# A change to a kernel

A Trainium2 kernel in raw Bass for eight cores. Each change is traced through the code before it is run; then its result is given, and at the end why.

## The inputs

From the reference program:

~~~python
D_MODEL = 2048
BATCH = 2
SEQ = 4096
DEPTH = 2
DEC_BATCH = 16
DEC_SEQ = 16
PAST_LEN = 2048
CHUNK = 64
N_MIXERS = 2
N_CONV_LAYERS = (DEPTH + 1) // 2
N_ATTN_LAYERS = DEPTH // 2
CONV_WIDTH = 31
CONV_STATE = CONV_WIDTH - 1
HEAD_DIM = 64
N_HEADS = D_MODEL // HEAD_DIM
N_KV_HEADS = N_HEADS // 8
GROUP = N_HEADS // N_KV_HEADS
QKV_DIM = (N_HEADS + 2 * N_KV_HEADS) * HEAD_DIM
WINDOW = 128
WIN_CHUNKS = WINDOW // CHUNK
BAND = WINDOW + CHUNK
N_BUCKETS = 32
MAX_DISTANCE = 128
D_FF = -(-8 * D_MODEL // (3 * 256)) * 256
EPS = 1e-6
kernel_name = "streaming_conformer_swa_sink_hybrid_step"
def setup_inputs(seed: int = 0) -> dict:
    key = jax.random.key(seed)
    ks = jax.random.split(key, 32)
    def nrm(k, shape, scale):
        return jax.random.normal(k, shape, jnp.float32) * scale
    D = D_MODEL
    return {
        "x_prompt": nrm(ks[0], (BATCH, SEQ, D), 1.0),
        "x_sample": nrm(ks[1], (DEC_BATCH, DEC_SEQ, D), 1.0),
        "c_prompt": nrm(ks[2], (BATCH, D), 1.0),
        "c_sample": nrm(ks[3], (DEC_BATCH, D), 1.0),
        "state_conv": nrm(ks[4], (N_CONV_LAYERS, DEC_BATCH, CONV_STATE, D), 0.5),
        "cache_win_k": nrm(ks[5], (N_ATTN_LAYERS, DEC_BATCH, WINDOW, N_KV_HEADS, HEAD_DIM), 1.0),
        "cache_win_v": nrm(ks[6], (N_ATTN_LAYERS, DEC_BATCH, WINDOW, N_KV_HEADS, HEAD_DIM), 1.0),
        "w_mod": nrm(ks[7], (DEPTH, D, 6 * D), 0.5 * D ** -0.5),
        "b_mod": nrm(ks[8], (DEPTH, 6 * D), 0.02),
        "norm_mix": 1.0 + nrm(ks[9], (DEPTH, D), 0.02),
        "norm_ffn": 1.0 + nrm(ks[10], (DEPTH, D), 0.02),
        "w_pw1": nrm(ks[11], (N_CONV_LAYERS, D, 2 * D), D ** -0.5),
        "b_pw1": nrm(ks[12], (N_CONV_LAYERS, 2 * D), 0.02),
        "w_dw": nrm(ks[13], (N_CONV_LAYERS, CONV_WIDTH, D), CONV_WIDTH ** -0.5),
        "b_dw": nrm(ks[14], (N_CONV_LAYERS, D), 0.02),
        "conv_ln_g": 1.0 + nrm(ks[15], (N_CONV_LAYERS, D), 0.02),
        "conv_ln_b": nrm(ks[16], (N_CONV_LAYERS, D), 0.02),
        "w_pw2": nrm(ks[17], (N_CONV_LAYERS, D, D), D ** -0.5),
        "b_pw2": nrm(ks[18], (N_CONV_LAYERS, D), 0.02),
        "w_qkv": nrm(ks[19], (N_ATTN_LAYERS, D, QKV_DIM), D ** -0.5),
        "b_qkv": nrm(ks[20], (N_ATTN_LAYERS, QKV_DIM), 0.02),
        "w_o": nrm(ks[21], (N_ATTN_LAYERS, N_HEADS * HEAD_DIM, D), (N_HEADS * HEAD_DIM) ** -0.5),
        "b_o": nrm(ks[22], (N_ATTN_LAYERS, D), 0.02),
        "attn_sinks": nrm(ks[23], (N_ATTN_LAYERS, N_HEADS), 1.0),
        "rel_bias_table": nrm(ks[24], (N_HEADS, N_BUCKETS), 0.5),
        "w_gu": nrm(ks[25], (DEPTH, D, 2 * D_FF), D ** -0.5),
        "w_down": nrm(ks[26], (DEPTH, D_FF, D), D_FF ** -0.5),
        "norm_out": 1.0 + nrm(ks[27], (D,), 0.02),
    }
~~~

## The kernel

This version passes the check below. Parts that the changes do not touch are left out, as marked.

~~~python
import numpy as np
import concourse.bass as bass
import concourse.mybir as mybir
from concourse.bass_utils import run_bass_kernel_spmd
from contextlib import ExitStack
F32 = mybir.dt.float32
BF16 = mybir.dt.bfloat16
U8 = mybir.dt.uint8
AF = mybir.ActivationFunctionType
ALU = mybir.AluOpType
D = 2048
KC = 16
# ... lines 13 to 15 left out
NCORES = 8
# ... lines 17 to 22 left out
NSLOT = 34
# ... lines 24 to 54 left out
def ffn_schedule(li):
# ... lines 56 to 59 left out
    out += [("gu", 0), ("gu", 1)]
    for j in range(2, GSIZE[0]):
        out.append(("gu", j))
        if mods:
            out.append(mods.pop(0))
    for G in range(1, 6):
        for j in range(first[G], first[G + 1]):
            out.append(("gu", j))
# ... lines 68 to 85 left out
MODS_OF = []
for _n in (0, 0, 0, 0, 2, 2, 2, 2, 2, 2, 2, 2, 2, 2, 2, 2):
    MODS_OF.append(_m[:_n])
    _m = _m[_n:]
MODQ = [(0, b) for b in MODS0 + [b for ms in MODS_OF for b in ms] + list(range(40, 48))] + [(1, b) for b in range(48)]
MOD_AT = {q: i + 1 for i, q in enumerate(MODQ)}
VECQ = [(li, b // 8) for li, b in MODQ if b % 8 == 7]
VEC_AT = {q: i + 1 for i, q in enumerate(VECQ)}
GU_AT = {}
for _li in range(2):
    _q = [(0, 0), (0, 1), (1, 0), (1, 1), (0, 2), (1, 2)] + [(j, t) for j in range(2, NFF) for t in range(3)]
    for _i, (_j, _t) in enumerate(_q):
# ... lines 98 to 101 left out
def count_items():
    pw2 = [(("pw2", n, t), head_bank(n, t)) for t in range(3) for n in range(8)]
    pw2 += [(("pw2", 2 * b + h, t), x % 4) for x, (b, h, t) in enumerate(PW2_REST)]
    wo = [(("wo", 2 * b + h, t), x % 4) for x, (b, h, t) in enumerate(WO_ITEMS)]
    ffn = []
    for li in range(2):
        q = [(G, 4 * b + h, t) for G in range(5) for b in range(4) for h in range(4) for t in range(3)]
        f = [((li, G, n, t), 5 + x % 3) for x, (G, n, t) in enumerate(q)]
        f += [((li, 5, n, t), G5B[(16 * t + n) % 6]) for t in range(3) for n in range(16)]
        ffn.append(f)
    at, bank_of, before, last = {}, {}, {}, {}
    k = 0
    for name, items in (("pw2", pw2), ("ffn0", ffn[0]), ("wo", wo), ("ffn1", ffn[1])):
        had = {}
        for key, bank in items:
            k += 1
            at[key], bank_of[key], before[key] = k, bank, had.get(bank)
            had[bank] = k
        last[name] = had
    return at, bank_of, before, last
# ... lines 122 to 126 left out
          [("wo", 2 * b + h, t) for b, h, t in WO_ITEMS],
          [(1, 5, n, t) for t in range(3) for n in range(16)]]
XB_ITEMS = [("pw2", n, t) for t in range(3) for n in range(8)] + [("pw2", 2 * b + h, t) for b, h, t in PW2_REST]
# ... lines 130 to 135 stand in the diff
BEHIND.update({c: [c - 1] for c in range(7, 15)})
CHUNK0_A, CHUNK0_G = [0, 1, 3], [4, 5, 2]
def glu_done(m):
    return ("glu_r" if m < 3 * NRAW else "glu"), m + 1
def sig_done(m):
    return ("sig_r" if m < 3 * NRAW else "sig"), m + 1
def bias_done(c):
    return c // 2 + 1 if c < NHELD else c - NHELD + 3
# ... lines 144 to 167 left out
for _s in range(NSTEP):
    for _h in range(2):
# ... lines 170 to 176 stand in the diff
           "s_mm", "p_turn", "pv_mm", "o_turn"]
ACT_SEMS = ["silu_c", "n0_sq", "n0_std", "sig", "sig_r", "conv_out", "z_sq", "ln_std", "ln_silu", "n_sq", "n_std", "hb_act",
            "silu", "kv_out", "q_out", "exp", "pt_act", "o_out"]
DVE_SEMS = ["consts", "ident", "chain", "h0", "vec_read", "mod_free", "mod_vec", "scale", "shift", "g_bias", "glu", "glu_r", "dg", "z_copy", "ln_rstd", "ln_sub",
            "ln_mul", "res", "n_rstd", "t1", "smp", "act", "vt_out", "att_init", "s_bias", "pt_dve", "o_norm", "gate_b", "y_out"]
POOL_SEMS = ["hb_pool", "vs_ones", "sink", "x_bias"]
def build_nc():
    nc = bass.Bass("TRN2", target_bir_lowering=False)
    dt_in = lambda n, s: nc.dram_tensor(n, list(s), F32, kind="ExternalInput").ap()
# ... lines 186 to 195 left out
    wcv = dt_in("wcv", (128, KC, 4 * NSLOT))
# ... lines 197 to 214 left out
    with es:
# ... lines 216 to 219 left out
        RING = sb("RING", (128, 4, 4096), BF16)
# ... lines 221 to 257 left out
        W4 = carve(UBraw, 27648, (128, KC, 4 * NSLOT), F32)
        Xf = X[:].rearrange("p c t -> p (c t)")
        raw = lambda c, w_, lo, hi: Xf[:, 2 * NH * c + NH * w_ + lo:2 * NH * c + NH * w_ + hi]
        slot = lambda s: RING[:, s, :] if s < 4 else Xf[:, 10752 + 2048 * (s - 4):10752 + 2048 * (s - 3)].bitcast(BF16)
# ... lines 262 to 291 left out
        sem = {n: es.enter_context(nc.semaphore(n)) for n in DMA_SEMS + PE_SEMS + ACT_SEMS + DVE_SEMS + POOL_SEMS}
        te, ve, se, ge, sy = nc.tensor, nc.vector, nc.scalar, nc.gpsimd, nc.sync
# ... lines 294 to 304 left out
        def load_next(name, src, s, done):
            nslot[s] += 1
            place[name], landed[name], freed[name] = len(plan), (f"slot{s}", 16 * nslot[s]), in_slot[s]
            plan.append((name, src, s))
            in_slot[s] = done
        def plan_ring():
            def early(b, s):
                load_next(f"mod0_{b}", wmod[b], s, ("mod", MOD_AT[0, b]))
            def held(c, s):
                load_next(f"pw1_{c}", wpw1[c], s, ("bias_mm", c + 1) if c < NHELD else ("glu_mm", 3 * c + 3))
            for b in range(8, 12):
                early(b, b - 8)
            held(0, 0)
            for b, s in ((12, 1), (13, 2), (14, 3), (15, 1)):
                early(b, s)
            held(1, 2)
            early(0, 4)
            early(1, 5)
            held(2, 3)
# ... lines 324 to 332 stand in the diff
                    q.append((f"pw1_{c}", wpw1[c], ("glu_mm", 3 * c + 3)))
                for b in MODS_OF[c]:
                    q.append((f"mod0_{b}", wmod[b], ("mod", MOD_AT[0, b])))
            for b in range(8):
                last = ITEM_AT["pw2", 3, 2] if b < 2 else ITEM_AT["pw2", 2 * b + 1, 2]
                q.append((f"pw2_{b}", wpw2[b], ("item_mm", last)))
                if b in (4, 5):
                    q.append((f"mod0_{36 + b}", wmod[36 + b], ("mod", MOD_AT[0, 36 + b])))
            def ffn_loads(li):
                for it in SCHED[li]:
                    if it[0] == "gu":
                        q.append((f"gu{li}_{it[1]}", wgu[44 * li + it[1]], ("up_mm", GU_AT[li, it[1], 2])))
# ... lines 345 to 352 left out
            for i, (name, src, done) in enumerate(q):
# ... lines 354 to 365 left out
            for i, (name, src, done) in enumerate(q):
# ... lines 367 to 369 left out
        def ring(name):
            _, src, s = plan[place[name]]
            a, b = src.shape[1], src.shape[2]
            return slot(s)[:, 0:a * b].rearrange("p (a b) -> p a b", b=b)
# ... lines 374 to 400 left out
        def tensor_program():
            mm = te.matmul
            now = {"mod": 0, "flushed": 0, "q": 0}
# ... lines 404 to 414 left out
            def vec_read(x):
                return (sem["mod_free"], (x + 1) // 8) if x % 8 == 7 else (sem["vec_read"], x + 1 - x // 8)
            def vec_block(v, i):
                name = f"mod0_{8 * v + i}"
                te.wait_ge(sem[landed[name][0]], landed[name][1])
                x = i if v else 8 + i
                if x >= 2:
                    te.wait_ge(*vec_read(x - 2))
                wv = slot(plan[place[name]][2]).rearrange("p (k j m) -> p k j m", j=4, m=64)
                for k in range(KC):
                    for j in range(4):
                        m = mm(PS[6 + i % 2][32 * j:32 * j + 32, 64 * i:64 * i + 64], lhsT=SCT[:, k, :], rhs=wv[:, k, j, :], start=k == 0, stop=k == KC - 1,
                               tile_position=(0, 32 * j))
                m.then_inc(sem["mod"], 1)
            def warm(bi, count):
                for _ in range(count):
                    mm(PS[bi][:, 0:512], lhsT=ONESB[:], rhs=SCT[:].rearrange("p k r -> p (k r)"), start=True, stop=True)
            te.wait_ge(sem["silu_c"], 1)
            te.wait_ge(sem["ident"], 1)
            for c in range(KC):
                te.wait_ge(sem["n0_sq"], c + 1)
                for ti, (a, b_) in enumerate(tiles0):
                    i = mm(PS[ti][:, 0:b_ - a], lhsT=ONESB[:], rhs=SQ0[:, c % 2, a:b_], start=c == 0, stop=c == KC - 1)
                i.then_inc(sem["n0_sum"], 1)
            def chunk0(k):
                te.wait_ge(sem["h0"], k + 1)
                w = ring("pw1_0")
                for q, ti in enumerate(ORD0):
                    a, b_ = tiles0[ti]
# ... lines 444 to 447 left out
            for i in range(4):
                vec_block(1, i)
# ... lines 450 to 452 left out
            for i in range(4, 8):
                vec_block(1, i)
                chunk0(2 * i - 2)
# ... lines 456 to 462 stand in the diff
                    warm(3, WARM_AT[c])
                te.wait_ge(sem[f"up{c % 2}"], 64 * (c // 2 + 1))
                te.wait_ge(sem["dg"], c + 1)
                dgv = DG[:, c % 2, :].rearrange("p (s m) -> p s m", m=32)
                upv = UP[:, c % 2, :].rearrange("p (g b) -> p g b", b=NBLK)
                for po in range(4):
                    bi = 3 + po % 2
                    if 4 * c + po >= 2:
                        te.wait_ge(sem["conv_out"], 4 * c + po - 1)
                    last = len(CSLOTS[po]) - 1
                    for i, (b, s) in enumerate(CSLOTS[po]):
                        for g in range(4):
                            m = mm(PS[bi][32 * g:32 * g + 32, 0:312], lhsT=dgv[:, NSLOT * g + s, :], rhs=upv[:, g, 8 + b:320 + b],
                                   start=i == 0, stop=i == last, tile_position=(0, 32 * g))
                    m.then_inc(sem["conv_mm"], 1)
            def zstats(c):
# ... lines 479 to 482 left out
                for (bi, src) in ((5, ZB), (6, ZSQ)):
                    for j in range(4):
# ... lines 485 to 497 stand in the diff
                        if c == NHELD:
                            te.wait_ge(sem["shift"], 1)
                    n, kk = b_ - a, 3 * c + q
                    te.wait_ge(sem["glu"], kk - 1)
                    for k in range(KC):
                        mm(PS[kk % 2][:, 0:n], lhsT=w[:, k, 0:128], rhs=HB[:, k, a:b_], start=k == 0, stop=k == KC - 1)
                    te.wait_ge(sem["sig"], kk)
                    for k in range(KC):
                        i = mm(PS[2][:, 0:n], lhsT=w[:, k, 128:256], rhs=HB[:, k, a:b_], start=k == 0, stop=k == KC - 1)
                    i.then_inc(sem["glu_mm"], 1)
# ... lines 508 to 519 stand in the diff
                    mod_block(0, b, 7)
                for z in BEHIND.get(c, []):
                    conv(z)
            def held_bias(c):
                w = ring(f"pw1_{c}")
                for w_ in range(2):
                    o = 6 * (c % 2) + 3 * w_
                    for k in range(KC):
                        i = mm(PS[3 + c // 2][:, o:o + 3], lhsT=w[:, k, 128 * w_:128 * w_ + 128], rhs=HB[:, k, NH:NH + 3], start=k == 0, stop=k == KC - 1)
                i.then_inc(sem["bias_mm"], 1)
            chunk(1)
            vec_block(0, 0)
            vec_block(0, 1)
            chunk(2)
            vec_block(0, 2)
            vec_block(0, 3)
# ... lines 536 to 550 stand in the diff
            te.wait_ge(sem["conv_out"], 63)
            warm(3, 6)
            zstats(15)
            warm(3, 17)
            te.wait_ge(sem["ln_rstd"], 1)
            te.wait_ge(sem["ld_sel"], 16)
# ... lines 557 to 565 left out
            def sums(v, upto):
                while now["flushed"] < 48 * v + upto:
                    i = now["flushed"] - 48 * v
                    t = NITEMS[v][i][-1]
                    mine = [x for x, key in enumerate(NITEMS[v]) if key[-1] == t]
                    n = CN[NLAY[v]][t]
                    if v in (1, 3) and i == mine[0]:
                        if t == 0:
                            te.wait_ge(sem["res"], ITEM_LAST[f"ffn{v // 2}"][5])
# ... lines 575 to 581 left out
                    now["flushed"] += 1
            for b in range(3):
                te.wait_ge(sem[landed[f"pw2_{b}"][0]], landed[f"pw2_{b}"][1])
            warm(HEADB[3], 7)
            made = 0
            for t in range(3):
                wide = 6 if t < 2 else 4
                for n in range(wide):
                    if ITEM_BEFORE["pw2", n, t]:
                        te.wait_ge(sem["res"], ITEM_BEFORE["pw2", n, t])
                    if t > 0 and n == 0:
                        warm(HEADB[0], 8)
                if t == 0:
                    te.wait_ge(sem["mod_free"], VEC_AT[0, 3])
                for k in range(KC):
# ... lines 597 to 602 left out
                    if k >= 3 and k % 2 == 1:
                        sums(0, max(now["flushed"], made - (8 - (k - 1) // 2)))
                sums(0, made)
                made += wide - 1
                for n in range(wide, 8):
# ... lines 608 to 610 left out
                    te.wait_ge(sem["res"], ITEM_BEFORE["pw2", n, t])
# ... lines 612 to 615 left out
                    sums(0, now["flushed"] + 1)
                    made += 1
                made += 1
            def projection(wname, v, items, parts_of):
                for x, (b, h, t) in enumerate(items):
# ... lines 621 to 624 left out
                    if ITEM_BEFORE[key]:
                        te.wait_ge(sem["res"], ITEM_BEFORE[key])
# ... lines 627 to 632 left out
                    if v == 0 and (b, h, t) in ((4, 1, 2), (5, 1, 2)):
                        if b == 4:
                            te.wait_ge(sem["res"], ITEM_AT["pw2", 5, 1])
                        mod_block(0, 36 + b, 7)
                    sums(v, 48 - len(items) + max(0, x - 1))
            projection("pw2", 0, PW2_REST, lambda t: [(0, TN[t], rhs0)])
            def ffn(li):
# ... lines 640 to 646 stand in the diff
                        te.wait_ge(sem[landed[f"gu{li}_{j}"][0]], landed[f"gu{li}_{j}"][1])
                    w = ring(f"gu{li}_{j}")
                    n = CN[lay][t]
                    if x >= 2:
                        te.wait_ge(sem["silu"], g - 2)
                    else:
                        te.wait_ge(sem["res"], before[i])
                    if j == 0 and t == 2:
                        te.wait_ge(sem["smp"], 6 * norm_in + 6)
                    for k in range(KC):
                        if j == 0:
                            name, val = hb_count(norm_in, t, k)
# ... lines 659 to 668 stand in the diff
                        te.wait_ge(sem["res"], before[2 + i])
# ... lines 670 to 675 stand in the diff
                    w = ring(f"dn{li}_{G}_{n // 4}")
                    if n == 0:
                        te.wait_ge(sem["act"], GU_AT[li, FIRST[G + 1] - 1, t])
                    if ITEM_BEFORE[key]:
                        te.wait_ge(sem["res"], ITEM_BEFORE[key])
# ... lines 681 to 688 left out
                gu(0, 0, lambda: sums(norm_in, 48))
                gu(0, 1)
                gu(1, 0)
                gu(1, 1)
                gu(0, 2)
                gu(1, 2)
                for it in SCHED[li][2:]:
                    if it[0] == "gu":
                        te.wait_ge(sem[landed[f"gu{li}_{it[1]}"][0]], landed[f"gu{li}_{it[1]}"][1])
                        for t in range(3):
                            gu(it[1], t)
# ... lines 700 to 721 left out
            def kv_group(which, gp, t):
# ... lines 723 to 729 left out
                else:
                    te.wait_ge(sem["res"], ITEM_LAST["ffn0"][kx])
# ... lines 732 to 751 left out
            def q_products(count):
                for _ in range(count):
                    x, k = now["q"] // KC, now["q"] % KC
                    if x == 48:
                        return
                    now["q"] += 1
                    n, t = x // 3, x % 3
                    b, N = n // 2, CN[1][t]
                    if k == 0:
                        if x % 6 == 0:
                            te.wait_ge(sem[landed[f"q_{b}"][0]], landed[f"q_{b}"][1])
                        if x >= 2:
                            te.wait_ge(sem["q_out"], x - 1)
                    i = mm(PS[x % 2][:, 0:N], lhsT=ring(f"q_{b}")[:, k, 128 * (n % 2):128 * (n % 2) + 128], rhs=hv(k, 1, t),
                           start=k == 0, stop=k == KC - 1)
                    if k == KC - 1:
                        i.then_inc(sem["q_mm"], 1)
            te.wait_ge(sem["kv_out"], 12)
            q_products(16)
            for x in range(11):
                bi = 2 + x % 2
                te.wait_ge(*((sem["vt_out"], x - 1) if x >= 2 else (sem["res"], ITEM_LAST["ffn0"][bi])))
                for gp in range(2):
                    if x < 9:
                        i = mm(PS[bi][:, 128 * gp:128 * gp + 128], lhsT=VN[:, gp, 128 * x:128 * x + 128], rhs=IDB[:], start=True, stop=True)
                    else:
                        s = x - 9
                        i = mm(PS[bi][0:16, 128 * gp:128 * gp + 128], lhsT=VN[:, gp, 1152 + 16 * s:1168 + 16 * s], rhs=IDB[:],
# ... lines 780 to 786 stand in the diff
                kind, x, i, q = ASTEPS[s]
                nq = 6 * (x if kind == "p" else 4 * x + 3) + 6
                if i == 0:
                    te.wait_ge(sem["q_out"], nq)
# ... lines 791 to 847 left out
            for s in range(NSTEP + 6):
# ... lines 849 to 852 left out
                q_products(6)
# ... lines 854 to 857 left out
                q_products(6)
# ... lines 859 to 863 left out
        def vector_program():
            tt, stt, copy = ve.tensor_tensor, ve.scalar_tensor_tensor, ve.tensor_copy
            now = {"chain": 0, "scale": 0}
            def chained(inst):
                now["chain"] += 1
                inst.then_inc(sem["chain"], 1)
                ve.wait_ge(sem["chain"], now["chain"])
# ... lines 871 to 887 left out
            def make_scale(li, v, nname):
                A = AMB[:, now["scale"] % 2]
                now["scale"] += 1
# ... lines 891 to 893 left out
                ve.wait_ge(sem["scale"], now["scale"])
# ... lines 895 to 901 left out
            ve.wait_ge(sem["ld_vec"], 48)
# ... lines 903 to 911 left out
            def vec_block(v, i):
                o = VO["bmod"] + 16 * v + 2 * i
                n = slice(16 * v + 2 * i, 16 * v + 2 * i + 2)
                mt = MT[:, 64 * (i % 2):64 * (i % 2) + 64]
                ve.wait_ge(sem["mod"], MOD_AT[0, 8 * v + i])
                m = ve.transpose(out=mt, in_=PS[6 + i % 2][:, 64 * i:64 * i + 64])
                if i < 7:
                    m.then_inc(sem["vec_read"], 1)
                    ve.wait_ge(sem["vec_read"], i + 1 if v else 8 + i)
                else:
                    m.then_inc(sem["mod_free"], 1)
                    ve.wait_ge(sem["mod_free"], VEC_AT[0, v])
                m = tt(out=MOD[:, 0, n, :], in0=mt.rearrange("p (n r) -> p n r", r=32)[:, :, 0:3],
                       in1=VTs[:, o:o + 2].unsqueeze(2).to_broadcast([128, 2, 3]), op=ALU.add)
                if i < 7:
                    chained(m)
                else:
                    m.then_inc(sem["mod_vec"], 1)
                    ve.wait_ge(sem["mod_vec"], VEC_AT[0, v])
            for ti, (a, b_) in enumerate(tiles0):
                ve.wait_ge(sem["n0_std"], ti + 1)
# ... lines 933 to 936 left out
            for i in range(8):
                vec_block(1, i)
# ... lines 939 to 944 left out
                else:
                    m.then_inc(sem["scale"], 1)
                    now["scale"] = 1
# ... lines 948 to 955 left out
            def z_copy(c):
                ve.wait_ge(sem["conv_out"], 4 * c + 4)
                if c >= 2:
                    ve.wait_ge(sem["z_sum"], c - 1)
# ... lines 960 to 973 stand in the diff
                ve.tensor_scalar(out=BB[:, c, 0, :], in0=bank[:, 416:419], scalar1=vcol("bpa", c), scalar2=None, op0=ALU.add)
                ve.tensor_scalar(out=BB[:, c, 1, :], in0=PS[2][:, 416:419], scalar1=vcol("bpg", c), scalar2=None, op0=ALU.add).then_inc(sem["g_bias"], 1)
                ve.wait_ge(sem["g_bias"], bias_done(c))
            def gated(c):
                u, us = glu_views(c)
                if c >= 2:
                    ve.wait_ge(sem[f"up{c % 2}"], 64 * (c // 2))
                if c == 0:
                    ve.wait_ge(sem["ld_stu"], 16)
                copy(out=us[:, :, :, 0:8], in_=STB[:, c, :].rearrange("p (f s b) -> p f s b", s=2, b=8))
                for q, ti in enumerate(ORD0):
                    m = 3 * c + q
                    a, b_ = tiles0[ti]
                    sg = SG[:, m % 2, :]
                    src = raw(c, 0, a, b_) if c < NRAW else PS[m % 2][:, 0:b_ - a]
                    if c >= NRAW and q == 0:
                        ve.wait_ge(sem["glu_mm"], m + 1)
                        biases(c, PS[m % 2])
                    ve.wait_ge(sem[sig_done(m)[0]], sig_done(m)[1])
                    def glu(out, lo, hi, w_, cond=0):
                        v = lambda ap: ap if w_ is None else ap.rearrange("p (f b) -> p f b", b=w_)
                        return stt(out=out, in0=v(src[:, lo:hi]), scalar=BB[:, c, 0, cond:cond + 1], in1=v(sg[:, lo:hi]), op0=ALU.add, op1=ALU.mult)
                    if ti == 0:
                        glu(u[:, :, 0:8], 0, 32, 8)
                        glu(u[:, :, 8:104], 32, 416, 96).then_inc(sem[glu_done(m)[0]], 1)
                        ve.wait_ge(sem[glu_done(m)[0]], glu_done(m)[1])
                        ve.tensor_scalar_mul(out=u[:, :, 0:40], in0=u[:, :, 0:40], scalar1=FLAG[:, 0:1])
                    elif ti == 1:
                        glu(u[:, :, 104:200], 0, 384, 96).then_inc(sem[glu_done(m)[0]], 1)
                    else:
                        glu(u[:, :, 200:296], 0, 384, 96)
                        if c >= 2:
                            ve.wait_ge(sem[f"uf{c % 2}"], 16 * (c // 2))
                        v = lambda ap: ap[:, 0:384].rearrange("p (f b) -> p f b", b=96)[:, :, 88:96]
                        stt(out=UFs[:, c % 2, 0:32].rearrange("p (f b) -> p f b", b=8), in0=v(src), scalar=BB[:, c, 0, 0:1], in1=v(sg),
                            op0=ALU.add, op1=ALU.mult)
                        for s in range(2):
                            glu(us[:, :, s, 8:12], 384 + 16 * s, 400 + 16 * s, 4, 1 + s)
                            i = glu(UFs[:, c % 2, 32 + 16 * s:48 + 16 * s], 384 + 16 * s, 400 + 16 * s, None, 1 + s)
                        i.then_inc(sem[glu_done(m)[0]], 1)
            def taps(c):
                if c >= 2:
                    ve.wait_ge(sem["conv_mm"], 4 * c - 4)
                tt(out=DG[:, c % 2, :].rearrange("p (s m) -> p s m", m=32), in0=ID32[:].unsqueeze(1).to_broadcast([128, 4 * NSLOT, 32]),
                   in1=W4[:, c, :].unsqueeze(2).to_broadcast([128, 4 * NSLOT, 32]), op=ALU.mult).then_inc(sem["dg"], 1)
            keep(0)
            keep(1)
# ... lines 1021 to 1031 stand in the diff
                o = VO["bpa"]
                tt(out=BB[:, c:c + 2], in0=PS[3 + c // 2][:, 0:12].rearrange("p (c w r) -> p c w r", w=2, r=3),
                   in1=VTs[:, o:o + 32].rearrange("p (w c) -> p c w", w=2)[:, c:c + 2].unsqueeze(3).to_broadcast([128, 2, 2, 3]),
                   op=ALU.add).then_inc(sem["g_bias"], 1)
# ... lines 1036 to 1051 stand in the diff
            z_copy(1)
            gated(4)
            for c in range(NRAW, KC):
                gated(c)
                for z in range(4, 6) if c == NRAW else [c]:
                    taps(z)
                    if z == 4:
                        z_copy(2)
                for b in MODS_OF[c - 1] + MODS_OF[c] if c == NRAW else MODS_OF[c]:
                    if b % 8 == 7:
                        mod_vector(0, b // 8, 7)
                for z in [3] if c == NRAW else INSIDE.get(c, []) + BEHIND[c]:
# ... lines 1064 to 1085 left out
            def resid(key, li, gate):
# ... lines 1087 to 1097 left out
                i.then_inc(sem["res"], 1)
# ... lines 1099 to 1145 left out
            def projection(v, items, li):
                first = len(items) - 12
                for x, (b, h, t) in enumerate(items):
# ... lines 1149 to 1282 left out
        def scalar_program():
            act = se.activation
            now = {"q": 0}
            se.wait_ge(sem["ld_ct"], 16)
            se.wait_ge(sem["consts"], 1)
            act(out=SCT[:, :, 0:3], in_=CTs[:], func=AF.Silu).then_inc(sem["silu_c"], 1)
            for c in range(KC):
                if c % 4 == 0:
                    se.wait_ge(sem[f"ld_x{c // 4}"], 16)
                    if c == 0:
                        se.wait_ge(sem["ld_xp"], 16)
# ... lines 1294 to 1298 left out
            for ti, (a, b_) in enumerate(tiles0):
                act(out=RSTD0[:, a:b_], in_=PS[ti][:, 0:b_ - a], func=AF.Sqrt, bias=EPSC[:, 0:1], scale=1.0).then_inc(sem["n0_std"], 1)
            def conv_out(c):
# ... lines 1302 to 1310 left out
                if c >= 2:
                    se.wait_ge(sem["z_sum"], c - 1)
# ... lines 1313 to 1329 stand in the diff
                            conv_out(z)
                    a, b_ = tiles0[ti]
                    src = raw(c, 1, a, b_) if c < NRAW else PS[2][:, 0:b_ - a]
                    if c >= NRAW:
                        se.wait_ge(sem["glu_mm"], m + 1)
                    if q == 0:
                        se.wait_ge(sem["g_bias"], bias_done(c))
                    if m >= 2:
                        se.wait_ge(sem[glu_done(m - 2)[0]], glu_done(m - 2)[1])
                    for lo, hi, cond in ([(0, 384, 0), (384, 400, 1), (400, 416, 2)] if ti == 2 else [(0, b_ - a, 0)]):
                        i = act(out=SG[:, m % 2, lo:hi], in_=src[:, lo:hi], func=AF.Sigmoid, bias=BB[:, c, 1, cond:cond + 1])
# ... lines 1341 to 1355 stand in the diff
                for z in BEHIND[c]:
                    conv_out(z)
# ... lines 1358 to 1367 left out
            def square(v, i):
# ... lines 1369 to 1371 left out
                se.wait_ge(sem["res"], ITEM_AT[key])
# ... lines 1373 to 1375 left out
            def std(v, t):
                se.wait_ge(sem["n_sum"], 48 * v + max(i for i, key in enumerate(NITEMS[v]) if key[-1] == t) + 1)
# ... lines 1378 to 1495 left out
            def q_out(count):
                for _ in range(count):
                    now["q"] += 1
                    if now["q"] % KC or now["q"] > 48 * KC:
                        continue
                    x = now["q"] // KC - 1
                    n, t, bi = x // 3, x % 3, x % 2
                    se.wait_ge(sem["q_mm"], x + 1)
                    i = act(out=qa_view(n, t), in_=PS[bi][:, 0:CP[1][t]].rearrange("p (f q i) -> p f q i", f=4, i=16), func=AF.Identity,
                            scale=0.125, bias=BQ8[:, n:n + 1])
                    if t == 2:
                        i = act(out=qs_view(n), in_=PS[bi][:, 384:416].rearrange("p (s i) -> p s i", i=16), func=AF.Identity,
                                scale=0.125, bias=BQ8[:, n:n + 1])
# ... lines 1509 to 1515 stand in the diff
                if s >= 2:
                    se.wait_ge(sem["p_turn"], 2 * (s - 2) + h + 1)
# ... lines 1518 to 1535 left out
            for s in range(NSTEP + 6):
# ... lines 1537 to 1542 left out
                q_out(6)
# ... lines 1544 to 1547 left out
                q_out(6)
# ... lines 1549 to 1554 left out
        def gpsimd_program():
            now = {"load": 0, "q": 0}
            def loads(upto):
                while now["load"] <= place[upto]:
                    name, src, s = plan[now["load"]]
# ... lines 1560 to 1565 stand in the diff
                    now["load"] += 1
            def scaled(v, t, chunks):
                lay = NLAY[v]
                n = CP[lay][t]
                for c in chunks:
                    ge.wait_ge(sem["t1"], 48 * v + 16 * t + c + 1)
                    ge.tensor_scalar(out=hv(c, lay, t, True), in0=cv3(T1[:, c % 3, 0:n], lay, t), scalar1=NA[v][:, c, 0:1],
                                     scalar2=NSH[v][:, c, 0:1], op0=ALU.mult, op1=ALU.add).then_inc(sem["hb_pool"], 1)
            FOUR = (1, 5, 9, 13)
            ge.wait_ge(sem["ld_x2"], 16)
            loads("mod0_7")
            ge.dma_start(out=STB, in_=stU).then_inc(sem["ld_stu"], 16)
            loads("pw2_3")
            def x_bias(n, parts):
                for (lo, hi, col) in parts:
                    i = ge.tensor_scalar(out=X[:, n, lo:hi], in0=X[:, n, lo:hi], scalar1=G1B[:, n, col:col + 1], scalar2=None, op0=ALU.add)
# ... lines 1582 to 1584 left out
            ge.wait_ge(sem["gate_b"], 1)
            for x, key in enumerate(XB_ITEMS):
# ... lines 1587 to 1589 left out
                ge.wait_ge(sem[f"xr{4 * t + n // 4}"], 16)
# ... lines 1591 to 1606 left out
            ge.wait_ge(sem[slot3_done[0]], slot3_done[1])
            ge.memset(SLOT3[:, 2 * NKT:2 * NKT + 1040], 1.0).then_inc(sem["vs_ones"], 1)
            ge.wait_ge(sem["vs_ones"], 1)
            for s in range(2):
                ge.dma_start(out=KT[:, :, 1152 + 144 * s:1280 + 144 * s], in_=ckT[s]).then_inc(sem["ld_cache"], 16)
# ... lines 1612 to 1618 stand in the diff
                    now["q"] += 1
                    if now["q"] % (6 * KC) == 0 and now["q"] <= 48 * KC:
                        b = now["q"] // (6 * KC) - 1
                        loads(f"q_{b + 2}" if b < 6 else f"wo_{b - 6}")
            for s in range(NSTEP + 6):
                q_loads(6)
                if 0 <= s - 1 < NSTEP:
                    e = 321 + att_span(s - 1)[1] - 1
                    ge.wait_ge(sem["exp"], 2 * s)
                    if s >= 5:
                        ge.wait_ge(sem["o_norm"], s - 4)
                    o = 4 * ((s - 1) % 4)
                    ge.tensor_copy(out=ESK[:, o:o + 4].rearrange("p (j h) -> p h j", h=2), in_=PB[:, (s - 1) % 2, :, 0:e + 1:e]).then_inc(sem["sink"], 1)
# ... lines 1632 to 1642 left out
        def sync_program():
            sy.dma_start(out=CTs[:], in_=cT).then_inc(sem["ld_ct"], 16)
            sy.dma_start(out=FLAG[:], in_=flag_d).then_inc(sem["ld_vec"], 16)
            sy.dma_start(out=VTs[:], in_=vecsT).then_inc(sem["ld_vec"], 16)
            sy.dma_start(out=MT[:], in_=identf).then_inc(sem["ld_vec"], 16)
            for q in range(4):
# ... lines 1649 to 1656 stand in the diff
                sy.wait_ge(sem[glu_done(3 * c + 2)[0]], 3 * c + 3)
                if c >= 2:
                    sy.wait_ge(sem["conv_mm"], 4 * c - 4)
                for ph in range(4):
                    sy.dma_start(out=UP[32 * ph:32 * ph + 32, c % 2, :].rearrange("p (g b) -> p g b", b=NBLK), in_=u[:, ph, :]).then_inc(sem[f"up{c % 2}"], 16)
                sy.dma_start(out=ucT[128 * c:128 * c + 128, :], in_=UFs[:, c % 2, :]).then_inc(sem[f"uf{c % 2}"], 16)
            sy.wait_ge(sem["ln_rstd"], 1)
            for t in (1, 2):
                for (j, lo, n, o) in PIECES[t]:
                    for g in range(4):
                        sy.dma_start(out=MR0[32 * g:32 * g + 32, t - 1:t + 2:2, o:o + n], in_=LST[32 * j:32 * j + 32, :, lo:lo + n]).then_inc(
                            sem["ln_far"], 16)
            for t in range(3):
                for p in range(3, KC, 4):
                    sy.wait_ge(sem["ln_silu"], 16 * t + p + 1)
                    sy.dma_start(out=X[:, p - 3:p + 1, TS[t]:TS[t] + TN[t]], in_=xr[:, p - 3:p + 1, 32 + TS[t]:32 + TS[t] + TN[t]]).then_inc(
                        sem[f"xr{4 * t + p // 4}"], 16)
            flat = lambda ap: ap.rearrange("s d w -> (s d w)").rearrange("(a b) -> a b", b=3584)
            sy.dma_start(out=flat(cs_head), in_=flat(csin)).then_inc(sem["st"], 16)
            for s in range(2):
                sy.dma_start(out=ks_o[s], in_=ck[s, 16:128, :]).then_inc(sem["st"], 16)
                sy.dma_start(out=vs_o[s], in_=cv[s, 16:128, :]).then_inc(sem["st"], 16)
            sy.wait_ge(sem["kv_out"], 10)
            sy.dma_start(out=vT_o, in_=KVF[1]).then_inc(sem["kvo1"], 16)
            sy.wait_ge(sem["kv_out"], 12)
            sy.dma_start(out=kT_o, in_=KVF[0]).then_inc(sem["kvo0"], 16)
            sy.wait_ge(sem["vt_out"], 11)
            sy.wait_ge(sem["kvo0"], 16)
            sy.wait_ge(sem["kvo1"], 16)
            for q in range(len(ABLOCKS)):
                if q >= 2:
                    sy.wait_ge(sem["s_bias"], 2 * max(s for s in range(NSTEP) if ASTEPS[s][3] == q - 2) + 2)
                sy.dma_start(out=STG[q % 2], in_=biasA[q]).then_inc(sem[f"stg{q % 2}"], 16)
            for t in range(3):
                n = CN[1][t]
                for c in range(KC):
                    if t == 0:
                        sy.wait_ge(sem["y_out"], c + 1)
                        sy.dma_start(out=yT[128 * c:128 * c + 128, 0:256].rearrange("p (f b) -> p f b", b=64), in_=xv(c, 1, 0)).then_inc(sem["y"], 16)
                    elif c % 4 == 3:
                        sy.wait_ge(sem["y_out"], 16 * t + c + 1)
                        sy.dma_start(out=yv[:, c - 3:c + 1, CO[1][t]:CO[1][t] + n], in_=X[:, c - 3:c + 1, TS[t]:TS[t] + n]).then_inc(sem["y"], 16)
            sy.wait_ge(sem["y"], 24 * 16)
            sy.wait_ge(sem["uf0"], 8 * 16)
            sy.wait_ge(sem["uf1"], 8 * 16)
            sy.wait_ge(sem["st"], 5 * 16)
# ... lines 1703 to 1712 left out
def _host_inputs(inp):
# ... lines 1714 to 1742 left out
    for q, (src, x) in enumerate([(0, 0), (0, 1), (0, 2), (0, 3), (1, 0), (0, 4), (0, 5), (0, 6), (0, 7), (1, 1)]):
# ... lines 1744 to 1758 left out
    wcv = np.zeros((4, 32, 16, 4, NSLOT), np.float32)
    for po in range(4):
        for (b, s) in CSLOTS[po]:
            for pi in range(4):
                w = 4 * b + pi - po + 30
                if 0 <= w <= 30:
                    wcv[pi, :, :, :, s] = w_dw[w][chan].transpose(1, 0, 2)
    wcv = wcv.reshape(128, KC, 4 * NSLOT)
# ... lines 1767 to 1772 left out
    for li in range(2):
# ... lines 1774 to 1818 left out
def kernel(**inputs):
# ... lines 1820 to 1823 left out
    res = run_bass_kernel_spmd(nc, maps, core_ids=list(range(NCORES)))
# ... lines 1825 to 1862 left out
~~~

## The check

Each version is built for the chip and then run in the instruction-level simulator with its race detector on. The run must end, and the outputs must be finite and agree with the reference within bounds. A version can fail by a data race, a semaphore race, a deadlock, NaN or inf, wrong values, a read of memory that it has not written, or a refusal by the build. The simulator fills memory that was never written with NaN and refuses most reads of bytes that still belong to an earlier tile. The race detector takes semaphore waits and drains, with what follows from them, as order. Queue order serves between TensorE's matmuls and transposes, except in the row-tile case below; on another engine it does not order a compute instruction's write after an earlier compute instruction's read, whatever the distance. It also counts as data races, when nothing orders them, two engines on one PSUM bank and 32-partition quadrant, reads included; two matmuls from different row tiles of one tiling mode into one bank and quadrant; and two Pool instructions in which different Q7 cores both read or both write the same 16 partitions, the cores being counted from each operand's start partition. A wait on an engine's compute instruction covers its earlier compute instructions. Most reads of SBUF or PSUM bytes last written under another tensor's name are refused, padding included.

## Change 1, to the kernel above

~~~diff
--- before.py
+++ after.py
@@ -130,6 +130,7 @@
 XB_AT = {key: i + 1 for i, key in enumerate(XB_ITEMS)}
 XB_AT.update({("wo", n, t): len(XB_ITEMS) + n + 1 for n in range(KC) for t in range(3)})
 ORD0 = [2, 0, 1]
+ORD_OF = lambda c: [0, 1, 2] if c == NHELD else ORD0
 NHELD, NRAW = 4, 5
 INSIDE = {4: [0], 5: [2], 6: [4], 15: [14]}
 BEHIND = {4: [1], 5: [3], 6: [5], 15: []}
@@ -170,7 +171,7 @@
         _e = pt_engine(_s, _h)
         _c[_e] += 1
         PT_AT[_s, _h] = (f"pt_{_e}", _c[_e])
-DMA_SEMS = [f"slot{i}" for i in range(8)] + ["ld_ct", "ld_vec", "ld_x0", "ld_x1", "ld_x2", "ld_x3", "ld_xp", "ld_w4", "ld_sel",
+DMA_SEMS = [f"slot{i}" for i in range(8)] + ["ld_ct", "ld_vec", "ld_x0", "ld_x1", "ld_x2", "ld_x3", "ld_xp", "ld_w4a", "ld_w4", "ld_sel",
             "ld_stu", "ld_cache", "ln_far", "up0", "up1", "uf0", "uf1"] + [f"xr{i}" for i in range(12)] + \
            ["st", "kvo0", "kvo1", "stg0", "stg1", "y"]
 PE_SEMS = ["n0_sum", "mod", "bias_mm", "glu_mm", "conv_mm", "z_sum", "spread", "item_mm", "n_sum", "up_mm", "gate_mm", "kv_mm", "vt_mm", "q_mm",
@@ -324,9 +325,10 @@
             early(2, 6)
             early(3, 4)
             held(3, 1)
-            for b, s in ((4, 5), (5, 6), (6, 4), (7, 5)):
+            for b, s in ((4, 5), (5, 6), (6, 4)):
                 early(b, s)
             held(4, 7)
+            early(7, 5)
             q = []
             for c in range(NHELD, 16):
                 if c > NHELD:
@@ -456,7 +458,7 @@
                 chunk0(2 * i - 1)
             chunk0(14)
             chunk0(15)
-            WARM_AT = {1: 60, 14: 10, 15: 17}
+            WARM_AT = {14: 10, 15: 17}
             def conv(c):
                 if c in WARM_AT:
                     te.wait_ge(sem["conv_out"], 4 * c - 1)
@@ -485,13 +487,14 @@
                         i = mm(PS[bi][32 * j:32 * j + 32, 0:296], lhsT=ONESB[:, 0:32], rhs=src[:, c % 2, 296 * j:296 * j + 296],
                                start=c == 0, stop=c == KC - 1, tile_position=(0, 32 * j))
                 i.then_inc(sem["z_sum"], 1)
-            def chunk(c):
-                if c == NHELD:
+            def chunk(c, qs=(0, 1, 2)):
+                if c == NHELD and qs[0] == 0:
                     te.wait_ge(sem["glu"], 3 * c - 1)
                     warm(0, 12)
                 te.wait_ge(sem[landed[f"pw1_{c}"][0]], landed[f"pw1_{c}"][1])
                 w = ring(f"pw1_{c}")
-                for q, ti in enumerate(ORD0):
+                for q in qs:
+                    ti = ORD_OF(c)[q]
                     a, b_ = tiles0[ti]
                     if c >= NHELD and ti == 2:
                         b_ += 3
@@ -508,12 +511,14 @@
                     if q == 0:
                         for z in INSIDE.get(c - 1, []) + BEHIND.get(c - 1, []):
                             zstats(z)
-                        if c == NHELD:
-                            held_bias(2)
-                            held_bias(3)
-                    if q == 1:
+                    if q == 1 and c != NHELD:
                         for z in INSIDE.get(c, []):
                             conv(z)
+                if qs[-1] < 2:
+                    return
+                if c == NHELD:
+                    for z in INSIDE[c]:
+                        conv(z)
                 for b in MODS_OF[c]:
                     if b % 8 == 0:
                         te.wait_ge(sem["mod_free"], VEC_AT[0, b // 8] - 1)
@@ -536,15 +541,18 @@
             chunk(3)
             for i in range(4, 7):
                 vec_block(0, i)
-            te.wait_ge(*vec_read(13))
-            warm(7, 30)
+            chunk(NHELD, (0,))
             vec_block(0, 7)
             te.wait_ge(sem["shift"], 1)
             te.wait_ge(sem["glu"], 3)
             te.wait_ge(sem["sig"], 3)
             held_bias(0)
             held_bias(1)
-            for c in range(NHELD, KC):
+            chunk(NHELD, (1,))
+            held_bias(2)
+            held_bias(3)
+            chunk(NHELD, (2,))
+            for c in range(NRAW, KC):
                 chunk(c)
             conv(15)
             zstats(14)
@@ -640,7 +648,7 @@
                 lay, v = li, 2 * li
                 norm_in, stage = 2 * li, f"ffn{li}"
                 before = ITEM_LAST[("pw2", "wo")[li]]
-                def gu(j, t, mid=None):
+                def gu(j, t, behind=None):
                     g = GU_AT[li, j, t]
                     x, i = g - 132 * li - 1, (g - 1) % 2
                     if t == 0 and j < 2:
@@ -659,10 +667,6 @@
                             te.wait_ge(sem[name], val)
                         m = mm(PS[i][:, 0:n], lhsT=w[:, k, 0:128], rhs=hv(k, lay, t), start=k == 0, stop=k == KC - 1)
                     m.then_inc(sem["gate_mm"], 1)
-                    if mid is not None:
-                        te.wait_ge(sem["res"], before[2 + i])
-                        warm(2 + i, 9 if li == 0 else 6)
-                        mid()
                     if x >= 2:
                         te.wait_ge(sem["act"], g - 2)
                     else:
@@ -670,6 +674,8 @@
                     for k in range(KC):
                         m = mm(PS[2 + i][:, 0:n], lhsT=w[:, k, 128:256], rhs=hv(k, lay, t), start=k == 0, stop=k == KC - 1)
                     m.then_inc(sem["up_mm"], 1)
+                    if behind is not None:
+                        behind()
                 def down(G, n, t):
                     key = (li, G, n, t)
                     bi, N, o = ITEM_BANK[key], CN[lay][t], CO[lay][t]
@@ -780,7 +786,7 @@
                                start=True, stop=True)
                 i.then_inc(sem["vt_mm"], 1)
                 q_products(6)
-            q_products(14)
+            q_products(14 + KC)
             te.wait_ge(sem["ld_cache"], 64)
             te.wait_ge(sem["att_init"], 1)
             def scores(s):
@@ -960,14 +966,14 @@
                 copy(out=ZB[:, c % 2, :], in_=X[:, c, :]).then_inc(sem["z_copy"], 1)
             def keep(c, qs=(0, 1, 2)):
                 for q in qs:
-                    ti = ORD0[q]
+                    ti = ORD_OF(c)[q]
                     a, b_ = tiles0[ti]
                     kk = 3 * c + q
                     bank = PS[CHUNK0_A[q] if c == 0 else kk % 2]
                     ve.wait_ge(sem["glu_mm"], kk + 1)
                     if c == 0 and q == 0:
                         ve.wait_ge(sem["h0"], KC)
-                    if c >= NHELD and q == 0:
+                    if c >= NHELD and ti == 2:
                         biases(c, bank)
                     copy(out=raw(c, 0, a, b_), in_=bank[:, 0:b_ - a]).then_inc(sem["glu"], 1)
             def biases(c, bank):
@@ -1021,11 +1027,16 @@
             vec_block(0, 0)
             vec_block(0, 1)
             keep(2)
+            ve.wait_ge(sem["ld_w4a"], 16)
+            taps(0)
             vec_block(0, 2)
             vec_block(0, 3)
             keep(3)
-            for i in range(4, 8):
+            for i in range(4, 7):
                 vec_block(0, i)
+            taps(1)
+            keep(4, [0])
+            vec_block(0, 7)
             copy(out=HB[:, :, NH:NH + 3], in_=SH0).then_inc(sem["shift"], 1)
             def held_bias(c):
                 ve.wait_ge(sem["bias_mm"], c + 2)
@@ -1036,16 +1047,13 @@
                 ve.wait_ge(sem["g_bias"], bias_done(c))
             held_bias(0)
             gated(0)
+            gated(1)
+            keep(4, [1])
             held_bias(2)
-            keep(4, [0])
-            ve.wait_ge(sem["ld_w4"], 16)
-            taps(0)
-            keep(4, [1])
-            gated(1)
-            taps(1)
+            gated(2)
             keep(4, [2])
             z_copy(0)
-            gated(2)
+            ve.wait_ge(sem["ld_w4"], 16)
             taps(2)
             gated(3)
             taps(3)
@@ -1313,17 +1321,18 @@
                 act(out=ZSQ[:, c % 2, :], in_=X[:, c, :], func=AF.Square).then_inc(sem["z_sq"], 1)
             def keep(c, qs=(0, 1, 2)):
                 for q in qs:
-                    ti = ORD0[q]
+                    ti = ORD_OF(c)[q]
                     a, b_ = tiles0[ti]
                     kk = 3 * c + q
                     se.wait_ge(sem["glu_mm"], kk + 1)
                     if c == 0 and q == 0:
                         se.wait_ge(sem["h0"], KC)
-                    if c >= NHELD and q == 0:
+                    if c >= NHELD and ti == 2:
                         se.wait_ge(sem["g_bias"], bias_done(c))
                     act(out=raw(c, 1, a, b_), in_=PS[CHUNK0_G[q] if c == 0 else 2][:, 0:b_ - a], func=AF.Identity).then_inc(sem["sig"], 1)
-            def sigmoids(c):
-                for q, ti in enumerate(ORD0):
+            def sigmoids(c, qs=(0, 1, 2)):
+                for q in qs:
+                    ti = ORD0[q]
                     m = 3 * c + q
                     if q == 2 and c >= NRAW:
                         for z in INSIDE.get(c, []):
@@ -1341,15 +1350,16 @@
                     i.then_inc(sem[sig_done(m)[0]], 1)
             for c in range(NHELD):
                 keep(c)
+            keep(4, [0])
             sigmoids(0)
-            keep(4, [0])
             sigmoids(1)
             keep(4, [1])
+            sigmoids(2)
+            keep(4, [2])
             conv_out(0)
-            keep(4, [2])
-            sigmoids(2)
-            sigmoids(3)
+            sigmoids(3, (0, 1))
             conv_out(1)
+            sigmoids(3, (2,))
             sigmoids(4)
             for c in range(NRAW, KC):
                 sigmoids(c)
@@ -1509,7 +1519,7 @@
                     i.then_inc(sem["q_out"], 1)
             q_out(16 + 66)
             se.wait_ge(sem["att_init"], 1)
-            q_out(14)
+            q_out(14 + KC)
             def exps(s, h):
                 lo, nk = att_span(s)
                 se.wait_ge(sem["s_bias"], 2 * s + h + 1)
@@ -1560,6 +1570,8 @@
                     a, b = src.shape[1], src.shape[2]
                     if freed[name]:
                         ge.wait_ge(sem[freed[name][0]], freed[name][1])
+                    if name == f"mod0_{MODS_OF[5][1]}":
+                        ge.wait_ge(sem["up0"], 128)
                     if name == "pw2_1":
                         ge.wait_ge(sem["up1"], 512)
                     ge.dma_start(out=slot(s)[:, 0:a * b].rearrange("p (a b) -> p a b", b=b), in_=src).then_inc(sem[f"slot{s}"], 16)
@@ -1612,7 +1624,7 @@
                 ge.dma_start(out=VS[:, s, 0, :, 0:64], in_=cv[s].rearrange("p (g c) -> p g c", c=64)).then_inc(sem["ld_cache"], 16)
             scaled(1, 2, FOUR)
             loads("q_2")
-            now["q"] = 16 + 66 + 14
+            now["q"] = 16 + 66 + 14 + KC
             ge.wait_ge(sem["gate_b"], 2)
             def q_loads(count):
                 for _ in range(count):
@@ -1649,8 +1661,9 @@
                 sy.dma_start(out=X[:, 4 * q:4 * q + 4, :], in_=xr[:, 4 * q:4 * q + 4, 32:NH]).then_inc(sem[f"ld_x{q}"], 16)
                 if q == 0:
                     sy.dma_start(out=XP, in_=xr[:, :, 0:32]).then_inc(sem["ld_xp"], 16)
+            sy.dma_start(out=W4[:, 0:2, :], in_=wcv[:, 0:2, :]).then_inc(sem["ld_w4a"], 16)
             sy.wait_ge(sem["h0"], KC)
-            sy.dma_start(out=W4, in_=wcv).then_inc(sem["ld_w4"], 16)
+            sy.dma_start(out=W4[:, 2:KC, :], in_=wcv[:, 2:KC, :]).then_inc(sem["ld_w4"], 16)
             sy.dma_start(out=SEL[:], in_=self_d).then_inc(sem["ld_sel"], 16)
             for c in range(KC):
                 u, _ = glu_views(c)
~~~

### Trace

**1. Hunks, in order.**
- `ORD_OF`: chunk 4 (NHELD) takes tiles 0, 1, 2; other chunks keep 2, 0, 1.
- `DMA_SEMS`: adds `ld_w4a`.
- `plan_ring`: `held(4,7)` moves before `early(7,5)`.
- `WARM_AT`: loses entry 1.
- PE `chunk`: takes `qs`; for chunk 4, conv(0) moves behind tile q=2 and the held biases move out.
- PE main sequence: chunk 4 q=0 before `vec_block(0,7)`, q=1 after held_bias 0 and 1, q=2 after held_bias 2 and 3; the warm on PS[7] is gone.
- `gu`: `mid` becomes `behind`, after the up product.
- `q_products(14 + KC)`, matched on ACT and Pool.
- DVE and ACT `keep`: use `ORD_OF`, with biases at `ti == 2`.
- DVE sequence: taps(0) and taps(1) move early; held_bias(2) comes after gated(1).
- ACT sequence: reordered, and sigmoids(3) is split.
- Pool loads: one extra wait, `up0` 128.
- Sync: W4 is loaded in two parts.

**2. Chunk 4 indices.** kk = 12, 13, 14 on tiles 0, 1, 2. PE puts the a half in PS[0], PS[1], PS[0] and the g half in PS[2]. DVE `keep(4,[q])` reads PS[kk%2] and writes raw(4,0,a,b); ACT does the same from PS[2]. Both use `ORD_OF`, so tile and kk agree. The later `sigmoids(4)` and `gated(4)` read raw in ORD0 order, and all three tiles are kept by then. The extra three columns belong to ti=2, now q=2, and `biases` moved to `ti == 2` with them. These indices agree.

**3. Does chunk 4 q=0 collide with a slot?** Tile widths are 416, 384 and 416, so NH = 1216. Then raw(4,1) starts at 9728+1216 = 10944, inside slot 4 (10752 to 12800), which holds mod0_6. ACT writes there after glu_mm 13. PE raises 13 after `vec_block(0,6)`, the last reader of mod0_6. A wait on that product covers PE's earlier matmuls, so the early write is ordered.

**4. Does the new sequence deadlock?**
- PE q=0 waits glu 11 (keep(3) q=1) and sig 12. `vec_block(0,7)` then feeds DVE, which does keep(4,[0]), vec_block 7 and the shift copy. PE waits shift, then issues held_bias 0 and 1.
- q=1 waits glu 12 and sig 13 (ACT keep(4,[0])). q=2 waits glu 13 (DVE keep(4,[0])) and sig 14 (ACT keep(4,[1])).
- ACT reaches keep(4,[1]) after sigmoids(1), whose m=5 waits glu_r 4, from gated(1) q=0. DVE runs gated(1) before its keep(4,[1]), so it advances.
- sigmoids(2), m=6, needs g_bias 2 from DVE held_bias(2), which needs bias_mm 4. PE issues that after q=1.
- sigmoids(3) m=11 waits glu_r 10 from gated(3). DVE reaches it after z_copy(0), which needs conv_out 4, and taps(2), which needs conv_mm 4.

No cycle appears.

**5. taps(0) and taps(1) early: what waits went with their old place?** DVE raises dg 1 with taps(0). Before, the order was gated(0), held_bias(2), keep(4,[0]), taps(0); so dg 1 covered the DVE read in held_bias(2). Now taps(0) follows keep(2), long before held_bias(2). Which PE access leaned on that?

- PE `held_bias(2)` and `held_bias(3)` write `PS[3 + c // 2]`, which is PS[4], columns 0 to 11.
- DVE `held_bias(2)` reads `in0=PS[3 + c // 2][:, 0:12]`, also PS[4], on all partitions.
- PE conv(0) uses `bi = 3 + po % 2`: po=0 writes PS[3], po=1 writes PS[4] columns 0 to 311 on all four quadrants.

**6. Is conv(0) po=1 ordered behind that read?** Its waits in turn:
- `te.wait_ge(sem["up0"], 64)`: the four sync copies of c=0, issued after glu_r 3, the end of gated(0). DVE's held_bias(2) comes later, after gated(1) and keep(4,[1]).
- `te.wait_ge(sem["dg"], 1)`: taps(0), earlier still.
- `if 4 * c + po >= 2`: for c=0, po=0 and 1 have no conv_out wait.
- Earlier PE waits: shift 1; chunk 4 q=2's glu 13, which is DVE keep(4,[0]), before held_bias(2); sig 14, which is ACT keep(4,[1]). ACT's history there holds g_bias 1 and glu_r 4, nothing from g_bias 2.

The first ACT instruction depending on g_bias 2 is sigmoids(2), after the sig 14 increment, and PE does not wait for it before po=1. A wait for glu 14 would have covered nothing either, since keep(4,[1]) precedes held_bias(2). Chunk 5 asks for it only after conv(0) and conv(1).

So the PE write into PS[4] and the DVE read of PS[4] have no order between them. The Trainium skill's PSUM page says a TensorE write and a VectorE read on one bank and quadrant at once collide, and asks for a semaphore guard per bank and quadrant. Here even the bytes coincide: columns 0 to 11 hold the biases of chunks 2 and 3.

**7. Is PS[3] covered?** DVE held_bias(0) reads PS[3] before gated(0), so up0 64 covers it for po=0. Only bank 4 is open.

**8. W4 in two parts.** `ld_w4a` precedes taps(0) and covers W4[:,0:2], rows for c=0 and 1. `ld_w4` precedes taps(2). The first part is now copied before h0, into UBraw 27648 to 28736 (2·136·4 = 1088 bytes). The other carvings of UBraw are left out, so whether an earlier buffer lies there is not decided here.

**9. Remaining places.**
- q count: 16+66+14+16 = 112 on PE, ACT and Pool. x=6 completes, waiting q_out 5. Pool next triggers at 192 with b=1, loading q_3; q_2 is already loaded.
- `gu`: the up product keeps its wait through the `else` branch, and the sums run after up_mm, ahead of the t=2 products.
- Plan order: slot 7 has no earlier load, so `held(4,7)` passes without a wait; `early(7,5)` still waits for mod0_4.
- Pool's `up0` 128 needs c=2's copies, which follow gated(2). DVE gated(2) does not need that load.

**10. Weighing.** The order and counts hold and no cycle shows. The certain fault is the lost order in PS[4]: dg 1 no longer covers DVE held_bias(2), and conv(0) po=1 writes that bank with no other covering wait. The unseen carving around W4 could add another race of the same class. A data race on a PSUM bank is the forecast.

Verdict before the run: it fails with a data race (chance of passing: 6 in 100).

### Result

The version failed with a data race.

~~~text
PsumBankConflict: PSUM bank conflict (core 0): PE WRITE(ps4) and the earlier DVE READ(ps4) both use PSUM bank 4, partitions 0-31, and nothing orders them: the earlier instruction is DVE instruction #136 and engine PE is only synchronized with DVE instructions through #130.
Prior Instruction I-26061 : DVE TensorTensor out=[dt.float32@BB_set+12:[[96, 128], [1, 12]]] in=[dt.float32@ps4_set:[[512, 128], [1, 12]], dt.float32@VTs_set+258:[[404, 128], [1, 2], [16, 2], [0, 3]]] op=AluOpType.add  update:S[g_bias]++1
Current Instruction I-1873 :  PE Matmult out=[dt.float32@ps4_set:[[512, 32], [1, 312]]] in=[dt.bfloat16@UBraw_set+11264:[[18944, 128], [1, 312]], dt.bfloat16@UBraw_set+288:[[18944, 128], [1, 32]]] start_tensor_calc=True stop_tensor_calc=False tile_size=(128, 32) tile_position=(0, 0) 
~~~

## Trying a fix

Steps 5 and 6 found this fault. The message's DVE #136 is the read of ps4 in `held_bias(2)`, which updates `g_bias`; PE's write of 312 columns is `conv(0)` at po=1. PE knows DVE only through #130. PE must wait for `g_bias` 2 before `conv(0)`.

~~~diff
--- before.py
+++ after.py
@@ -518,4 +518,5 @@
                     return
                 if c == NHELD:
+                    te.wait_ge(sem["g_bias"], bias_done(2))
                     for z in INSIDE[c]:
                         conv(z)
~~~

`bias_done(2)` is 2, raised by the reported read itself. DVE needs `bias_mm` 4 and `glu_mm` 14 for it, both issued by PE before chunk 4's last tile, so no cycle forms. The third count of `g_bias` follows DVE's own wait for the second. Remaining risk lies in what the first fault hid: the longer `q_products` run, the moved `behind` sums and the extra Pool wait beside left-out lines. Chance of passing: 77 in 100.

The patched version passed the check.

The passing check confirms that the wait orders the reported read before `conv(0)`, and shows no second fault behind it; the patched version was not run on a chip. The patch cures the fault and keeps every hunk of the change. It gives up only the freedom of `conv(0)` at po=0 to start before that add. The wait could instead stand inside `conv`, before po=1 of chunk 0.

## Why change 1 failed

The deciding rule is the check's bank rule, which the Trainium skill's PSUM page states for the chip: a TensorE write and a VectorE read on one bank and quadrant at once collide. Before the change, `taps(0)` stood behind DVE `held_bias(2)`, so PE's `te.wait_ge(sem["dg"], c + 1)` covered the read. A chip is exposed too, as the conv also overwrites the biases; whether the timing meets was not run.

The trace in hindsight. Steps 5 and 6 decided it, and both hold: dg 1 lost its cover of DVE `held_bias(2)`, and up0 64, glu 13 and sig 14 were each followed to a DVE point before it. Step 8 left the early W4 copy open because the other carvings of UBraw are left out; the patched version has that copy and shows no race there under the check. Step 9 on `gu` rests partly on the left-out body of `sums`; the patched version has this edit as well. Step 9 also says that `held(4,7)` passes without a wait, but the starting values of `in_slot` are left out, so the printed code does not show that. Step 4's freedom from deadlock also holds there, with one wait added.

To carry over. When an instruction that raises a semaphore is moved earlier on its engine, list which earlier reads and writes the waits on that semaphore used to cover. For each later reuse of their memory by another engine (in PSUM, of their bank and quadrant), find another wait that still covers them, or add one.
